# A change to a kernel

A Trainium2 kernel in Tile. Each change is traced through the code before it is run; then its result is given, and at the end why.

## The inputs

From the reference program:

~~~python
D_MODEL = 1024
BATCH = 1
SEQ = 256
DEPTH = 2
D_POOL = D_MODEL // 2
POOL_WINDOWS = (2, 4, 8, 16)
N_POOL_GROUPS = len(POOL_WINDOWS)
POOL_GROUP = D_POOL // N_POOL_GROUPS
D_ATTN = D_MODEL // 2
HEAD_DIM = 64
N_HEADS = D_ATTN // HEAD_DIM
DILATED_PATTERNS = ((128, 1), (512, 4), (2048, 16))
Q_BLOCK = 128
D_IN = D_POOL + 3 * D_ATTN
D_FF = 2816
N_EXPERTS = 8
TOP_K = 2
D_FF_EXPERT = 3584
EPS = 1e-6
N_DENSE = (DEPTH + 1) // 2
N_MOE = DEPTH // 2
kernel_name = "hybrid_pool_dilated_attn_moe_block"
_drawn_inputs = setup_inputs
def setup_inputs(seed: int = 0) -> dict:
    key = jax.random.key(seed)
    ks = jax.random.split(key, 20)
    f32 = jnp.float32
    nrm = lambda k, shape, fan_in: jax.random.normal(k, shape, f32) * (fan_in ** -0.5)
    gain = lambda k, shape: 1.0 + 0.05 * jax.random.normal(k, shape, f32)
    return {
        "x": jax.random.normal(ks[0], (BATCH, SEQ, D_MODEL), f32),
        "norm_mix": gain(ks[1], (DEPTH, D_MODEL)),
        "w_in": nrm(ks[2], (DEPTH, D_MODEL, D_IN), D_MODEL),
        "w_pool": nrm(ks[3], (DEPTH, N_POOL_GROUPS, POOL_GROUP, POOL_GROUP), POOL_GROUP),
        "pool_scale": gain(ks[4], (DEPTH, D_POOL)),
        "attn_gain": gain(ks[5], (DEPTH, D_ATTN)),
        "w_out": nrm(ks[6], (DEPTH, D_MODEL, D_MODEL), D_MODEL),
        "norm_ffn": gain(ks[7], (DEPTH, D_MODEL)),
        "ffn_wg": nrm(ks[8], (N_DENSE, D_MODEL, D_FF), D_MODEL),
        "ffn_wu": nrm(ks[9], (N_DENSE, D_MODEL, D_FF), D_MODEL),
        "ffn_wd": nrm(ks[10], (N_DENSE, D_FF, D_MODEL), D_FF),
        "w_router": nrm(ks[11], (N_MOE, D_MODEL, N_EXPERTS), D_MODEL),
        "moe_wg": nrm(ks[12], (N_MOE, N_EXPERTS, D_MODEL, D_FF_EXPERT), D_MODEL),
        "moe_wu": nrm(ks[13], (N_MOE, N_EXPERTS, D_MODEL, D_FF_EXPERT), D_MODEL),
        "moe_wd": nrm(ks[14], (N_MOE, N_EXPERTS, D_FF_EXPERT, D_MODEL), D_FF_EXPERT),
        "final_norm": gain(ks[15], (D_MODEL,)),
    }
def setup_inputs(seed=0):
    import zlib
    import numpy as np
    out = dict(_drawn_inputs(seed))
    spreads = {}
    factors = {}
    for name, (base, spread) in spreads.items():
        noise = np.random.default_rng([zlib.crc32(name.encode()), seed]).standard_normal(out[name].shape)
        drawn = base * np.exp(spread * noise) if base else spread * noise
        out[name] = __import__('jax').numpy.asarray(drawn.astype(out[name].dtype))
    for name, factor in factors.items():
        out[name] = (out[name] * factor).astype(out[name].dtype)
    return out
~~~

## The kernel

This version passes the check below. Parts that the changes do not touch are left out, as marked.

~~~python
from contextlib import ExitStack
import numpy as np
import concourse.bass as bass
import concourse.tile as tile
from concourse import mybir
from concourse.bass import ds
from concourse._compat import with_exitstack
F32 = mybir.dt.float32
F32R = mybir.dt.float32r
BF16 = mybir.dt.bfloat16
I32 = mybir.dt.int32
AF = mybir.ActivationFunctionType
ALU = mybir.AluOpType
EngineType = mybir.EngineType
AX = mybir.AxisListType
P = 128
SEQ = 256
NT = 2
D = 1024
NK = 8
DEPTH = 2
NH = 8
HD = 64
NG = 4
D_FF = 2816
NFU = D_FF // 256
NE = 8
D_FFE = 3584
NC_E = D_FFE // 512
EPS = 1e-6
NEG = -1e30
PIECE = 2048
VROW = NH * 65 + 64
PAD = 16
HALF = PIECE // 2
RAW_BUFS = 9
MORE_BUFS = 3
SPLIT_BUFS = 4
LOOKAHEAD = 2
NO = NE - 1
NN = 3
HP = P // 2
WIDE_AHEAD = 3
G_MIX = 0
G_FFN = 16
G_POOL = 32
G_ATTN = 40
G_END = 48
C_ID = 0
C_GAIN = 128
C_CT = C_GAIN + G_END
C_BIAS = C_CT + 384
C_INV = C_BIAS + 384
C_TRI = C_INV + 64
C_TIE = C_TRI + 128
C_FIN = C_CT
C_IOTA = C_FIN + D
C_END = C_IOTA + 128
@with_exitstack
def hybrid_kernel(ctx: ExitStack, tc: tile.TileContext, x_d, cst_d, fin_d, router_d,
                  wpool_d, win_d, wout_d, ffn_d, moe_d, out_d):
    nc = tc.nc
    const = ctx.enter_context(tc.tile_pool(name="const", bufs=1))
    ring = ctx.enter_context(tc.tile_pool(name="ring", bufs=RAW_BUFS))
    small = ctx.enter_context(tc.tile_pool(name="small", bufs=2))
    work = ctx.enter_context(tc.tile_pool(name="work", bufs=2))
    ps = ctx.enter_context(tc.tile_pool(name="ps", bufs=2, space=bass.MemoryType.PSUM))
    xs = const.tile([P, NT, D], F32, name="xs")
    cst = const.tile([P, C_END], F32, name="cst")
    router = const.tile([P, NK, NE], F32, name="router")
    nc.scalar.dma_start(cst[:, 0:C_CT], cst_d[:, 0:C_CT])
    nc.sync.dma_start(xs[:, 0, :], x_d[0:P, :])
    gains = cst[:, C_GAIN:C_GAIN + G_END]
    ident = cst[:, C_ID:C_ID + P]
    junk = const.tile([P, 512], BF16, name="junk")
    half = const.tile([P, 1], F32, name="half")
# ... lines 77 to 80 left out
    def nm(s):
        uid[0] += 1
        return f"{s}_{uid[0]}"
    def bank(tag, bufs):
        return ps.tile([P, 512], F32, tag=tag, name=nm("ps" + tag), bufs=bufs)
    def bank_a():
        return bank("A", 4)
    def bank_s():
        return bank("S", 2)
    def bank_t():
        return bank("T", 2)
    more = []
    turn = [0]
    def raw_tile():
        i = turn[0]
        turn[0] += 1
        if more and i % (RAW_BUFS + MORE_BUFS) >= RAW_BUFS:
            return more[0].tile([P, PIECE], F32, tag="more", name=nm("raw"), bufs=MORE_BUFS)
        return ring.tile([P, PIECE], F32, tag="raw", name=nm("raw"), bufs=RAW_BUFS)
    class Split:
        def __init__(self, src, whole=True, dmas=1):
            self.raw = raw_tile()
            n = PIECE // dmas
            for i in range(dmas):
                nc.sync.dma_start(self.raw[:, i * n:(i + 1) * n], src[..., i * n:(i + 1) * n])
            self.parts = [None, None]
            if whole:
                for i in range(2):
                    self.part(i)
        def part(self, i):
            hi = ring.tile([P, HALF], F32R, tag="hi", name=nm("hi"), bufs=SPLIT_BUFS)
            lo = ring.tile([P, HALF], F32R, tag="lo", name=nm("lo"), bufs=SPLIT_BUFS)
            v = self.raw[:, i * HALF:(i + 1) * HALF]
            nc.scalar.activation(hi, v, AF.Copy)
            nc.vector.tensor_tensor(lo, v, hi.bitcast(F32), op=ALU.subtract)
            self.parts[i] = (hi, lo)
        def at(self, c0, n):
            i, c = divmod(c0, HALF)
            return tuple(v[:, c:c + n] for v in self.parts[i])
    stage = Split
    def mm3(out, x, w, first, last, x_moves=False):
        for i, (a, b) in enumerate(((x[0], w[0]), (x[1], w[0]), (x[0], w[1]))):
            lhs, rhs = (b, a) if x_moves else (a, b)
            nc.tensor.matmul(out, lhs, rhs, start=first and i == 0, stop=last and i == 2)
    def sumsq(ss, i, src, n):
        nc.scalar.activation(junk, src, AF.Square, scale=n ** -0.5, accum_out=ss[:, i:i + 1])
    def rstd_to(out, ss, parts):
        mean = small.tile([P, 1], F32, tag="mean", name=nm("mean"), bufs=4)
        if parts == 2:
            nc.vector.tensor_scalar(mean, ss[:, 0:1], ss[:, 1:2], EPS, op0=ALU.add, op1=ALU.add)
        else:
            nc.vector.tensor_scalar(mean, ss[:, 0:1], EPS, None, op0=ALU.add)
        nc.gpsimd.tensor_tensor(out, mean, half, op=ALU.pow)
    def new_ss():
        return small.tile([P, 2], F32, tag="ss", name=nm("ss"), bufs=4)
    def split_evac(*parts):
        for hi, lo, src, g in parts:
            if g is None:
                nc.scalar.activation(hi, src, AF.Copy)
            else:
                nc.scalar.activation(hi, src, AF.Copy, scale=g)
        for hi, lo, src, g in parts:
            if g is None:
                nc.vector.tensor_tensor(lo, src, hi.bitcast(F32), op=ALU.subtract)
            else:
                nc.vector.scalar_tensor_tensor(lo, src, g, hi.bitcast(F32), op0=ALU.mult, op1=ALU.subtract)
    def gain(base, k):
        return gains[:, base + k:base + k + 1]
    def turned(src, nk, hi, lo, k0, t, gbase):
        for kb in range(0, nk, 4):
            pt = bank_t()
            for k in range(4):
                nc.tensor.transpose(pt[:, k * P:(k + 1) * P], src[:, (kb + k) * P:(kb + k + 1) * P], ident)
            for k in range(4):
                split_evac((hi[:, k0 + kb + k, t * P:(t + 1) * P], lo[:, k0 + kb + k, t * P:(t + 1) * P],
                            pt[:, k * P:(k + 1) * P], gain(gbase, kb + k)))
    class Norm:
        def __init__(self):
            self.r = small.tile([P, NT], F32, tag="r", name=nm("r"), bufs=2)
        def of(self, t):
            return self.r[:, t:t + 1]
        def add(self, t, acc, prev):
            for nb in range(2):
                v = xs[:, t, nb * 512:(nb + 1) * 512]
                if prev is None:
                    nc.vector.tensor_tensor(v, v, acc[nb, t], op=ALU.add)
                else:
                    nc.vector.scalar_tensor_tensor(v, acc[nb, t], prev.of(t), v, op0=ALU.mult, op1=ALU.add)
        def stats(self, t):
            ss = new_ss()
            for nb in range(2):
                sumsq(ss, nb, xs[:, t, nb * 512:(nb + 1) * 512], D)
            rstd_to(self.of(t), ss, 2)
        def spread(self, pool):
            bank = bank_t()
            one = pool.tile([P, P], F32, tag="one", name=nm("one"), bufs=1)
            nc.gpsimd.memset(one, 1.0)
            for t in range(NT):
                diag = pool.tile([P, P], F32, tag="diag", name=nm("diag"), bufs=2)
                nc.vector.tensor_scalar(diag, ident, self.of(t), None, op0=ALU.mult)
                nc.tensor.matmul(bank[:, t * P:(t + 1) * P], one, diag, start=True, stop=True)
            bc = pool.tile([P, SEQ], F32, tag="rbc", name=nm("rbc"), bufs=1)
            nc.vector.tensor_copy(bc, bank[:, 0:SEQ])
            return bc.unsqueeze(1).to_broadcast([P, 2, SEQ])
    def tok(hi, lo, k, t):
        return hi[:, k, t * P:(t + 1) * P], lo[:, k, t * P:(t + 1) * P]
    def hpair(pool):
        return (pool.tile([P, NK, SEQ], F32R, tag="hh", name=nm("hh"), bufs=2),
                pool.tile([P, NK, SEQ], F32R, tag="hl", name=nm("hl"), bufs=2))
    def mixer(l, pool, norm, hh, hl, early=None):
        wpool = pool.tile([P, NG, P], F32, tag="wpool", name=nm("wpool"), bufs=1)
        va = pool.tile([P, NT, VROW], F32, tag="va", name=nm("va"), bufs=1)
        nc.gpsimd.memset(va, 1.0)
        up = pool.tile([P, NG, PAD + SEQ], F32, tag="up", name=nm("up"), bufs=1)
        nc.gpsimd.memset(up[:, :, 0:PAD], 0.0)
        qT = pool.tile([P, 4, SEQ], F32, tag="qT", name=nm("qT"), bufs=1)
        kT = pool.tile([P, 4, SEQ], F32, tag="kT", name=nm("kT"), bufs=1)
        def proj_t(piece, evac):
            w = stage(win_d[l, piece])
            pb = bank_a()
            for cb in range(2):
                for k in range(NK):
                    mm3(pb[:, cb * 256:(cb + 1) * 256], (hh[:, k, :], hl[:, k, :]), w.at(k * 256 + cb * P, P),
                        k == 0, k == NK - 1, x_moves=True)
            evac(pb.rearrange("p (c t) -> p c t", c=2))
        def scores(h):
            r0 = (h % 2) * HD
            q = qT[r0:r0 + HD, h // 2, :]
            k = kT[r0:r0 + HD, h // 2, :]
            sb = bank_s()
            nc.tensor.matmul(sb[:, 0:384], identb, biasb, start=True, stop=False)
            nc.tensor.matmul(sb[:, 128:384], q[:, P:SEQ], k, start=False, stop=False)
            nc.tensor.matmul(sb[:, 0:128], q[:, 0:P], k[:, 0:P], start=False, stop=True)
            m = small.tile([P, 2], F32, tag="m", name=nm("m"), bufs=4)
            nc.vector.tensor_reduce(m[:, 0:1], sb[:, 0:128], axis=AX.X, op=ALU.max)
            nc.vector.tensor_reduce(m[:, 1:2], sb[:, 128:384], axis=AX.X, op=ALU.max)
            nm_ = small.tile([P, 2], F32, tag="nm", name=nm("nm"), bufs=4)
            nc.vector.tensor_tensor(nm_, m, negr, op=ALU.mult)
            p = pool.tile([P, 512], F32, tag="p", name=nm("p"), bufs=4)
            nc.scalar.activation(p[:, 0:128], sb[:, 0:128], AF.Exp, bias=nm_[:, 0:1], scale=norm.of(0))
            nc.scalar.activation(p[:, 128:384], sb[:, 128:384], AF.Exp, bias=nm_[:, 1:2], scale=norm.of(1))
            return p
        wv = early or [stage(win_d[l, i]) for i in range(2)]
        if l == 0:
            nc.sync.dma_start(cst[:, C_CT:C_END], cst_d[:, C_CT:C_END])
            nc.sync.dma_start(router, router_d)
        nc.sync.dma_start(wpool, wpool_d[l])
        for t in range(NT):
            vb = bank_a()
            for i in range(2):
                for k in range(4):
                    kk = 4 * i + k
                    mm3(vb, tok(hh, hl, kk, t), wv[i].at(k * 512, 512), kk == 0, kk == NK - 1)
            nc.scalar.activation(va[:, t, 0:NH * 65].rearrange("p (h c) -> p h c", c=65)[:, :, 0:HD],
                                 vb.rearrange("p (h c) -> p h c", c=HD), AF.Copy, scale=norm.of(t))
        identb = pool.tile([P, P], BF16, tag="identb", name=nm("identb"), bufs=1)
        nc.vector.tensor_copy(identb, ident)
        biasb = pool.tile([P, 384], BF16, tag="biasb", name=nm("biasb"), bufs=1)
        nc.vector.tensor_copy(biasb, cst[:, C_BIAS:C_BIAS + 384])
        negr = small.tile([P, NT], F32, tag="negr", name=nm("negr"), bufs=2)
        nc.vector.tensor_scalar(negr, norm.r, -1.0, None, op0=ALU.mult)
        rbc = norm.spread(pool)
        probs = []
        for hb in range(2):
            proj_t(2 + 2 * hb, lambda v: nc.scalar.activation(qT[:, 2 * hb:2 * hb + 2, :], v, AF.Copy, scale=HD ** -0.5))
            proj_t(3 + 2 * hb, lambda v: nc.vector.tensor_tensor(kT[:, 2 * hb:2 * hb + 2, :], v, rbc, op=ALU.mult))
            for h in range(4 * hb, 4 * hb + 4):
                probs.append(scores(h))
        y = [pool.tile([P, D], F32, tag="xn", name=nm("y"), bufs=2) for t in range(NT)]
        for h in range(NH):
            pt = bank_t()
            for j in range(3):
                src = probs[h][:, (0, 128, 256)[j]:(0, 128, 256)[j] + P]
                nc.tensor.transpose(pt[:, j * P:(j + 1) * P], src, ident)
            pm = pool.tile([P, 384], F32, tag="pm", name=nm("pm"), bufs=2)
            nc.vector.tensor_tensor(pm, pt[:, 0:384], cst[:, C_CT:C_CT + 384], op=ALU.mult)
            pv = bank_s()
            nc.tensor.matmul(pv[:, 0:P], pm[:, 0:P], va[:, 0, h * 65:h * 65 + P], start=True, stop=True)
            nc.tensor.matmul(pv[:, P:2 * P], pm[:, P:2 * P], va[:, 0, h * 65:h * 65 + P], start=True, stop=False)
            nc.tensor.matmul(pv[:, P:2 * P], pm[:, 2 * P:3 * P], va[:, 1, h * 65:h * 65 + P], start=False, stop=True)
            rd = small.tile([P, 2], F32, tag="rd", name=nm("rd"), bufs=4)
            pvt = pv[:, 0:2 * P].rearrange("p (t c) -> p t c", t=NT)
            nc.vector.reciprocal(rd, pvt[:, :, HD])
            for t in range(NT):
                nc.vector.tensor_scalar(y[t][:, 512 + h * HD:512 + (h + 1) * HD], pvt[:, t, 0:HD], rd[:, t:t + 1],
                                        None, op0=ALU.mult)
        yh, yl = hpair(pool)
        dT = up[:, :, PAD:]
        def y_part(k0, t, src, gbase):
            part = y[t][:, k0 * P:k0 * P + 512]
            ss = new_ss()
            sumsq(ss, 0, src, 512)
            r = small.tile([P, 1], F32, tag="ry", name=nm("ry"), bufs=4)
            rstd_to(r, ss, 1)
            nc.vector.tensor_scalar(part, src, r, None, op0=ALU.mult)
            turned(part, 4, yh, yl, k0, t, gbase)
        for g2 in range(2):
            gs = slice(2 * g2, 2 * g2 + 2)
            proj_t(6 + g2, lambda v: nc.vector.tensor_tensor(up[:, gs, PAD:], v, rbc, op=ALU.mult))
            cur = up[:, gs, :]
            for step in range(2 * g2 + 2):
                sh = 1 << step
                lo = 2 * sh - 1
                n = 1 if step == 2 * g2 + 1 else 2
                nxt = pool.tile([P, 2, PAD + SEQ], F32, tag=f"win{step % 2}", name=nm("win"), bufs=1)
                nc.vector.tensor_tensor(nxt[:, 2 - n:, lo:], cur[:, 2 - n:, lo:],
                                        cur[:, 2 - n:, lo - sh:PAD + SEQ - sh], op=ALU.add)
                cur = nxt
                if step < 2 * g2:
# ... lines 290 to 292 left out
                head = pool.tile([P, PAD], F32, tag="head", name=nm("head"), bufs=2)
                nc.vector.tensor_tensor(head, win[:, PAD:2 * PAD],
                                        cst[:, C_INV + g * PAD:C_INV + (g + 1) * PAD], op=ALU.mult)
                nc.vector.tensor_tensor(dT[:, g, 0:PAD], head, up[:, g, PAD:2 * PAD], op=ALU.subtract)
                nc.vector.scalar_tensor_tensor(dT[:, g, PAD:], win[:, 2 * PAD:], 1.0 / (2 * sh),
                                               up[:, g, 2 * PAD:], op0=ALU.mult, op1=ALU.subtract)
        for t in range(NT):
            y_part(4, t, y[t][:, 512:D], G_ATTN + l * 4)
        acc = {(nb, t): bank_a() for t in range(NT) for nb in range(2)}
        def out_proj(kh, nb, t, w):
            for k in range(4):
                kk = 4 * kh + k
                mm3(acc[nb, t], tok(yh, yl, kk, t), w.at(k * 512, 512), kk == 4, kk == 3)
        for t in range(NT):
            zb = bank_t()
            for g in range(NG):
                nc.tensor.matmul(zb[:, g * P:(g + 1) * P], dT[:, g, t * P:(t + 1) * P], wpool[:, g, :],
                                 start=True, stop=True)
            y_part(0, t, zb, G_POOL + l * 4)
        for nb in range(2):
# ... lines 313 to 317 left out
    def dense_ffn(l, i, pool, norm, hh, hl):
        acc = {(nb, t): bank_a() for t in range(NT) for nb in range(2)}
        def gated(a, ub):
            nc.vector.tensor_tensor(a, a, ub, op=ALU.mult)
            return a
        def a_tile(n):
            return work.tile([P, 512], F32, tag="a", name=nm("a"), bufs=2)[:, 0:n]
        def parted(a):
            ah = pool.tile([P, 512], F32R, tag="p", name=nm("ah"), bufs=4)
            al = pool.tile([P, 512], F32R, tag="p", name=nm("al"), bufs=4)
            split_evac((ah, al, a, None))
            return ah, al
        def first_unit():
            ws = [stage(ffn_d[i, 0, n]) for n in range(2)]
            tb = bank_t()
            for t in range(NT):
                gu = bank_s()
                for n in range(2):
                    for k in range(NK):
                        mm3(gu[:, n * 256:(n + 1) * 256], tok(hh, hl, k, t), ws[n].at(k * 256, 256),
                            k == 0, k == NK - 1)
                a = a_tile(256)
                nc.scalar.activation(a, gu[:, 0:256], AF.Silu, scale=norm.of(t))
                gated(a, gu[:, 256:512])
                for cb in range(2):
                    nc.tensor.transpose(tb[:, cb * 256 + t * P:cb * 256 + (t + 1) * P], a[:, cb * P:(cb + 1) * P],
                                        ident)
            return parted(tb)
        def up_unit(j):
            banks = []
            for n in range(2):
                w = stage(ffn_d[i, j, n])
                b = bank_s()
                for cb in range(2):
                    for k in range(NK):
                        mm3(b[:, cb * 256:(cb + 1) * 256], (hh[:, k, :], hl[:, k, :]), w.at(k * 256 + cb * P, P),
                            k == 0, k == NK - 1, x_moves=True)
                banks.append(b)
            a = a_tile(512)
            nc.vector.tensor_tensor(a.rearrange("p (c t) -> p c t", c=2), banks[0].rearrange("p (c t) -> p c t", c=2),
                                    rbc, op=ALU.mult)
            nc.scalar.activation(a, a, AF.Silu)
            return parted(gated(a, banks[1]))
        def down_part(j, parts, w, t):
            for kk in range(2):
                c = kk * 256 + t * P
                for nb in range(2):
                    mm3(acc[nb, t], (parts[0][:, c:c + P], parts[1][:, c:c + P]), w.at(kk * D + nb * 512, 512),
                        j == 0 and kk == 0, j == NFU - 1 and kk == 1)
        prev = first_unit()
        rbc = norm.spread(pool)
        for j in range(1, NFU):
            parts = up_unit(j)
# ... lines 371 to 378 left out
    def handover(pool, gbase, acc=None, close=None, prev=None):
        norm = Norm()
        hh, hl = hpair(pool)
        for t in range(NT):
            if close is not None:
                close(t)
                norm.add(t, acc, prev)
            turned(xs[:, t, :], NK, hh, hl, 0, t, gbase)
            norm.stats(t)
        return norm, hh, hl
    def moe(l, pool, acc, close):
        hnh = pool.tile([P, NT, D], F32R, tag="hnh", name="hnh", bufs=1)
        hnl = pool.tile([P, NT, D], F32R, tag="hnl", name="hnl", bufs=1)
        logits = pool.tile([P, NT, NE], F32, tag="logits", name="logits", bufs=1)
        sel = pool.tile([P, NT, NE], BF16, tag="sel", name="sel", bufs=1)
        tie = cst[:, C_TIE:C_TIE + 64].rearrange("p (e j) -> p e j", j=NE)
        norm = Norm()
        grouter = pool.tile([P, NK, NE], F32, tag="grouter", name="grouter", bufs=1)
        nc.vector.tensor_tensor(grouter, router, gains[:, G_FFN + l * NK:G_FFN + (l + 1) * NK].unsqueeze(2)
                                .to_broadcast([P, NK, NE]), op=ALU.mult)
        trib = pool.tile([P, P], BF16, tag="trib", name="trib", bufs=1)
        nc.gpsimd.tensor_copy(trib, cst[:, C_TRI:C_TRI + P])
        oneb = pool.tile([P, P], BF16, tag="oneb", name="oneb", bufs=1)
        nc.gpsimd.memset(oneb, 1.0)
        def route(t):
            xn = xs[:, t, :]
            lb = bank_s()
            for kb in range(0, NK, 4):
                pt = bank_t()
                for k in range(4):
                    nc.tensor.transpose(pt[:, k * P:(k + 1) * P], xn[:, (kb + k) * P:(kb + k + 1) * P], ident)
                hk = work.tile([P, 512], F32, tag="a", name=nm("hk"), bufs=2)
                if kb:
# ... lines 412 to 414 left out
                for k in range(4):
                    nc.tensor.matmul(lb[0:NE, 0:P], grouter[:, kb + k, :], hk[:, k * P:(k + 1) * P],
                                     start=kb + k == 0, stop=kb + k == NK - 1)
            norm.stats(t)
            lt = pool.tile([NE, P], F32, tag="lt", name=nm("lt"), bufs=2)
            nc.vector.tensor_copy(lt, lb[0:NE, 0:P])
            lb2 = bank_s()
            nc.tensor.transpose(lb2[:, 0:NE], lt, ident[0:NE, 0:NE])
            nc.vector.tensor_scalar(logits[:, t, :], lb2[:, 0:NE], norm.of(t), None, op0=ALU.mult)
            shape = [P, NE, NE]
            l_e = logits[:, t, :].unsqueeze(2).to_broadcast(shape)
            l_j = logits[:, t, :].unsqueeze(1).to_broadcast(shape)
            gt = pool.tile(shape, F32, tag="gt", name=nm("gt"), bufs=2)
            eq = pool.tile(shape, F32, tag="eq", name=nm("eq"), bufs=2)
            nc.vector.tensor_tensor(eq, l_j, l_e, op=ALU.is_equal)
            nc.vector.tensor_tensor(gt, l_j, l_e, op=ALU.is_gt)
            nc.vector.tensor_tensor(eq, eq, tie, op=ALU.mult)
            nc.vector.tensor_tensor(gt, gt, eq, op=ALU.add)
            rank = pool.tile([P, NE], F32, tag="rank", name=nm("rank"), bufs=2)
            nc.vector.tensor_reduce(rank, gt, axis=AX.X, op=ALU.add)
            nc.vector.tensor_scalar(sel[:, t, :], rank, 1.5, None, op0=ALU.is_lt)
            split_evac((hnh[:, t, :], hnl[:, t, :], xn, None))
        for t in range(NT):
            close(t)
            norm.add(t, acc, None)
            route(t)
        cb = bank_s()
        nc.tensor.matmul(cb[:, 0:8], trib, sel[:, 0, :], start=True, stop=True)
        nc.tensor.matmul(cb[:, 8:16], oneb, sel[:, 0, :], start=True, stop=False)
        nc.tensor.matmul(cb[:, 8:16], trib, sel[:, 1, :], start=False, stop=True)
        slot = pool.tile([P, NT, NE], F32, tag="slot", name="slot", bufs=1)
        nc.vector.tensor_tensor(slot, sel, cb[:, 0:16].rearrange("p (t e) -> p t e", e=NE), op=ALU.mult)
        class Group:
            def __init__(self, wide, narrow=None):
                self.wide, self.narrow = wide, narrow
                self.n = P if narrow is None else P + HP
                self.pm = pool.tile([P, NT, 2 * P], F32R, tag="pm", name=nm("pm"), bufs=2)
                self.rslot = pool.tile([P, 2], F32, tag="rslot", name=nm("rslot"), bufs=3)
                self.banks = {}
                wide.group, wide.col = self, 0
                wide.xg = [pool.tile([P, NK, P], F32R, tag=tag, name=nm(tag), bufs=2) for tag in ("xh", "xl")]
                if narrow is not None:
                    narrow.group, narrow.col = self, 1
                    narrow.xg = pool.tile([P, NK, HP], F32, tag="xs", name=nm("xn"), bufs=2)
            def mask(self, i):
                t, col = i % NT, i // NT
                if col == 0:
                    nc.vector.tensor_scalar(self.pm[:, t, 0:P], cst[:, C_IOTA:C_IOTA + P], self.wide.slot_col(t),
                                            None, op0=ALU.is_equal)
                elif self.narrow is not None:
                    nc.vector.tensor_scalar(self.pm[:, t, P:2 * P].rearrange("p (b s) -> p b s", b=2),
                                            cst[:, C_IOTA:C_IOTA + HP].unsqueeze(1).to_broadcast([P, 2, HP]),
                                            self.narrow.slot_col(t), None, op0=ALU.is_equal)
            def gather(self, j):
                bank = self.banks[j] = bank_t()
                for i in range(2):
                    k = 2 * j + i
                    n = 0
                    for part in (hnh, hnl):
                        for t in range(NT):
                            nc.tensor.matmul(bank[:, i * 256:i * 256 + self.n], part[:, t, k * P:(k + 1) * P],
                                             self.pm[:, t, 0:self.n], start=n == 0, stop=n == 3)
                            n += 1
            def evac(self, j):
                bank = self.banks.pop(j)
                parts = []
                for i in range(2):
                    k = 2 * j + i
                    g = gain(G_FFN + l * NK, k)
                    parts.append((self.wide.xg[0][:, k, :], self.wide.xg[1][:, k, :], bank[:, i * 256:i * 256 + P], g))
                    if self.narrow is not None:
                        nc.scalar.activation(self.narrow.xg[:, k, :], bank[:, i * 256 + P:i * 256 + P + HP], AF.Copy,
                                             scale=g)
                split_evac(*parts)
            def gather_scale(self):
                self.rb = bank_t()
                for col in range(1 if self.narrow is None else 2):
                    for t in range(NT):
                        nc.tensor.matmul(self.rb[:, col:col + 1], self.pm[:, t, col * P:(col + 1) * P].bitcast(F32),
                                         norm.of(t), start=t == 0, stop=t == NT - 1)
            def evac_scale(self):
                n = 1 if self.narrow is None else 2
                nc.vector.tensor_copy(self.rslot[:, 0:n], self.rb[:, 0:n])
        class Job:
            def __init__(self, src, slot_col, gate_col):
                self.src, self.slot_col, self.gate_col = src, slot_col, gate_col
                self.y = None
                self.banks = {}
            def scale(self):
                return self.group.rslot[:, self.col:self.col + 1]
            def turn_mask(self):
                self.tb = bank_t()
                for t in range(NT):
                    nc.tensor.transpose(self.tb[:, t * P:(t + 1) * P],
                                        self.group.pm[:, t, self.col * P:(self.col + 1) * P].bitcast(F32), ident)
            def evac_mask(self):
                self.pT = pool.tile([P, NT * P], F32R, tag=self.kind + "pT", name=nm("pT"), bufs=1)
                nc.scalar.activation(self.pT, self.tb[:, 0:NT * P], AF.Copy)
            def evac_y(self, nb):
                yh = pool.tile([P, 512], F32R, tag="ah", name=nm("yh"), bufs=2)
                yl = pool.tile([P, 512], F32R, tag="al", name=nm("yl"), bufs=2)
                split_evac((yh, yl, self.y[nb], None))
                self.yp[nb] = yh, yl
            def add(self, nb, t):
                xv = xs[:, t, nb * 512:(nb + 1) * 512]
                nc.vector.scalar_tensor_tensor(xv, self.banks.pop((nb, t)), self.gate_col(t), xv, op0=ALU.mult, op1=ALU.add)
# ... lines 521 to 523 left out
            def start(self):
                self.y = [bank_s() for nb in range(2)]
                self.yp = {}
            def evac(self, nb):
                self.evac_y(nb)
            def scatter(self, nb, t):
                b = self.banks[nb, t] = bank_s()
                for i in range(2):
                    nc.tensor.matmul(b, self.pT[:, t * P:(t + 1) * P], self.yp[nb][i], start=i == 0, stop=i == 1)
# ... lines 533 to 535 left out
            def start(self):
                self.y = [bank_a()]
                self.yp = {}
            def evac(self, nb):
                if nb == 0:
                    self.evac_y(0)
            def scatter(self, nb, t):
                b = self.banks[nb, t] = bank_a()
                rows = slice(nb * HP, (nb + 1) * HP)
                for i in range(2):
                    nc.tensor.matmul(b, self.pT[rows, t * P:(t + 1) * P], self.yp[0][i][rows, :], start=i == 0, stop=i == 1)
        class Chunk:
            def __init__(self, job, c):
                self.job, self.c = job, c
                self.n = 512 if job.splits else 256
            def silu(self):
                self.a = work.tile([P, 512], F32, tag="a", name=nm("a"), bufs=2)[:, 0:self.n]
                nc.scalar.activation(self.a, self.g[:, 0:self.n], AF.Silu, scale=self.job.scale())
            def gate_up(self):
                nc.vector.tensor_tensor(self.a, self.a, self.u[:, 0:self.n], op=ALU.mult)
            def turn(self):
                self.tb = bank_t()
                for j in range(self.n // P):
                    nc.tensor.transpose(self.tb[:, j * P:(j + 1) * P], self.a[:, j * P:(j + 1) * P], ident)
            def evac(self):
                if self.job.splits:
                    self.ah = pool.tile([P, 512], F32R, tag="ah", name=nm("ah"), bufs=2)
                    self.al = pool.tile([P, 512], F32R, tag="al", name=nm("al"), bufs=2)
                    split_evac((self.ah, self.al, self.tb, None))
                else:
                    self.aT = pool.tile([P, 256], F32, tag="aT", name=nm("aT"), bufs=1)
                    nc.vector.tensor_copy(self.aT, self.tb[:, 0:256])
# ... lines 568 to 596 left out
        def run(items, gathers):
# ... lines 598 to 607 left out
            def at(s, f, *a):
                before.setdefault(s, []).append((f, a))
            def then(s, f, *a):
                after.setdefault(s, []).append((f, a))
# ... lines 612 to 644 left out
            def fetch(s):
                kind, n, h = steps[s]
                if h % 2 == 0:
                    i = {"g": 0, "u": 2, "d": 4}[kind] + h // 2
                    pieces[s] = pieces[s + 1] = Split(chunks[n].job.src(chunks[n].c, i), whole=False)
                if chunks[n].job.splits:
                    pieces[s].part(h % 2)
            for s in range(LOOKAHEAD):
                fetch(s)
            for s in range(max(end, *before, *after) + 1):
                if s + LOOKAHEAD < end:
                    fetch(s + LOOKAHEAD)
# ... lines 657 to 674 left out
            for t in range(NT):
                for nb in range(2):
                    job.scatter(nb, t)
                    job.add(nb, t)
                final_stats(t)
        first = Wide(lambda c, i: moe_d[0, c, i], lambda t: slot[:, t, 0:1], lambda t: gate[:, t, 0:1])
# ... lines 681 to 689 left out
        for t in range(NT):
            nc.tensor.matmul(nb_[:, 0:NE], oneb, sel[:, t, :], start=t == 0, stop=t == NT - 1)
        counts = pool.tile([P, NE], F32, tag="counts", name="counts", bufs=1)
        nc.vector.tensor_copy(counts, nb_[:, 0:NE])
# ... lines 694 to 696 left out
        less = pool.tile(shape7, F32, tag="less", name="less", bufs=1)
        same = pool.tile(shape7, F32, tag="same", name="same", bufs=1)
        nc.vector.tensor_tensor(less, c_j, c_e, op=ALU.is_lt)
        nc.vector.tensor_tensor(same, c_j, c_e, op=ALU.is_equal)
        nc.vector.tensor_tensor(same, same, tie[:, 1:NE, 1:NE], op=ALU.mult)
        nc.vector.tensor_tensor(less, less, same, op=ALU.add)
        order = pool.tile([P, NO], F32, tag="order", name="order", bufs=1)
        nc.vector.tensor_reduce(order, less, axis=AX.X, op=ALU.add)
        iota0 = pool.tile([P, NO], F32, tag="iota0", name="iota0", bufs=1)
        nc.vector.tensor_scalar(iota0, cst[:, C_IOTA:C_IOTA + NO], -1.0, None, op0=ALU.add)
        place = pool.tile(shape7, F32, tag="place", name="place", bufs=1)
        nc.vector.tensor_tensor(place, order.unsqueeze(1).to_broadcast(shape7), iota0.unsqueeze(2).to_broadcast(shape7),
                                op=ALU.is_equal)
        def placed(out, v):
            tmp = pool.tile(shape7, F32, tag="placed", name=nm("placed"), bufs=2)
            nc.vector.tensor_tensor(tmp, place, v.unsqueeze(1).to_broadcast(shape7), op=ALU.mult)
            nc.vector.tensor_reduce(out, tmp, axis=AX.X, op=ALU.add)
        which = pool.tile([P, NO], F32, tag="which", name="which", bufs=1)
        placed(which, cst[:, C_IOTA:C_IOTA + NO])
        which_i = pool.tile([P, NO], I32, tag="which_i", name="which_i", bufs=1)
        nc.vector.tensor_copy(which_i, which)
        slot_o = pool.tile([P, NT, NO], F32, tag="slot_o", name="slot_o", bufs=1)
        for t in range(NT):
            placed(slot_o[:, t, :], slot[:, t, 1:NE])
        gate = pool.tile([P, NT, NE], F32, tag="gate", name="gate", bufs=1)
        mx = pool.tile([P, NT], F32, tag="mx", name="mx", bufs=1)
        nc.vector.tensor_reduce(mx, logits, axis=AX.X, op=ALU.max)
        dif = pool.tile([P, NT, NE], F32, tag="dif", name="dif", bufs=1)
        nc.vector.tensor_tensor(dif, logits, mx.unsqueeze(2).to_broadcast([P, NT, NE]), op=ALU.subtract)
        nc.scalar.activation(dif, dif, AF.Exp)
        nc.vector.tensor_tensor(dif, dif, sel, op=ALU.mult)
        den = pool.tile([P, NT], F32, tag="den", name="den", bufs=1)
        nc.vector.tensor_reduce(den, dif, axis=AX.X, op=ALU.add)
        rden = pool.tile([P, NT], F32, tag="rden", name="rden", bufs=1)
        nc.vector.reciprocal(rden, den)
        nc.vector.tensor_tensor(rden, rden, norm.r, op=ALU.mult)
        nc.vector.tensor_tensor(gate, dif, rden.unsqueeze(2).to_broadcast([P, NT, NE]), op=ALU.mult)
        gate_o = pool.tile([P, NT, NO], F32, tag="gate_o", name="gate_o", bufs=1)
        for t in range(NT):
            placed(gate_o[:, t, :], gate[:, t, 1:NE])
        room = pool.tile([P, NE], F32, tag="room", name="room", bufs=1)
        nc.vector.memset(room[:, 0:1], float(P))
        nc.vector.tensor_scalar(room[:, 1:NE], order, NN - 0.5, float(HP - P), op0=ALU.is_lt, op1=ALU.mult)
        nc.vector.tensor_scalar(room[:, 1:NE], room[:, 1:NE], float(P), None, op0=ALU.add)
        for t in range(NT):
            nc.vector.tensor_tensor(slot[:, t, 1:NE], slot[:, t, 1:NE], room[:, 1:NE], op=ALU.subtract)
        nc.vector.tensor_tensor(counts, counts, room, op=ALU.subtract)
        nc.vector.tensor_scalar(counts, counts, 0.0, None, op0=ALU.max)
        most = pool.tile([P, 1], F32, tag="most", name="most", bufs=1)
        nc.vector.tensor_reduce(most, counts, axis=AX.X, op=ALU.max)
        most_i = pool.tile([P, 1], I32, tag="most_i", name="most_i", bufs=1)
        nc.vector.tensor_copy(most_i, most)
        nc.gpsimd.dma_start(fin, fin_d.partition_broadcast(P))
        def ordered(kind, r):
            held = []
            def src(c, i):
                if not held:
                    held.append(nc.values_load(which_i[0:1, r:r + 1], engines=[EngineType.SP], min_val=1, max_val=NE - 1,
                                               skip_runtime_bounds_check_because="the place of one of seven experts"))
                return moe_d[ds(held[0], 1), c, i].rearrange("a p d -> p (a d)")
            return kind(src, lambda t: slot_o[:, t, r:r + 1], lambda t: gate_o[:, t, r:r + 1])
        narrow = [ordered(Narrow, r) for r in range(NN)]
        wide = [first] + [ordered(Wide, r) for r in range(NN, NO)]
# ... lines 760 to 762 left out
        rest = wc[WIDE_AHEAD:]
        for i, item in enumerate(sc):
            lo, hi = (len(rest) * j // (len(sc) - 1) for j in (i - 1, i)) if i else (0, 0)
            items += rest[lo:hi] + [item]
# ... lines 767 to 770 left out
        with tc.manual_schedule(engines={EngineType.PE, EngineType.DVE, EngineType.Activation}):
            run(items, gathers)
        n_most = nc.values_load(most_i[0:1, 0:1], min_val=0, max_val=SEQ,
                                skip_runtime_bounds_check_because="a count of the 256 tokens")
        with tc.If(n_most > 0):
            nc.vector.tensor_scalar(slot[:, :, 0], slot[:, :, 0], float(P), None, op0=ALU.subtract)
            with tc.For_i(0, NE) as e:
                cnt = small.tile([P, 1], I32, tag="cnt", name="cnt")
                nc.vector.tensor_copy(cnt, counts[:, ds(e, 1)])
                n_e = nc.values_load(cnt[0:1, 0:1], min_val=0, max_val=SEQ,
                                     skip_runtime_bounds_check_because="a count of the 256 tokens")
                with tc.If(n_e > 0):
                    sg_ = small.tile([P, 2, NT], F32, tag="slot_gate", name="slot_gate")
# ... lines 784 to 797 left out
            for t in range(NT):
                final_stats(t)
    fin = cst[:, C_FIN:C_FIN + D]
    rfin = const.tile([P, NT], F32, name="rfin")
    def final_stats(t):
        ss = new_ss()
        for nb in range(2):
            sumsq(ss, nb, xs[:, t, nb * 512:(nb + 1) * 512], D)
        rstd_to(rfin[:, t:t + 1], ss, 2)
    with tc.tile_pool(name="dense", bufs=2) as pool:
        early = [stage(win_d[0, 0], dmas=2)]
        nc.sync.dma_start(xs[:, 1, :], x_d[P:SEQ, :])
        early.append(stage(win_d[0, 1], dmas=2))
        norm, *h = handover(pool, G_MIX)
        acc, close = mixer(0, pool, norm, *h, early)
        norm, *h = handover(pool, G_FFN, acc, close)
        acc, close = dense_ffn(0, 0, pool, norm, *h)
        norm, *h = handover(pool, G_MIX + NK, acc, close, norm)
        acc, close = mixer(1, pool, norm, *h)
    with tc.tile_pool(name="moe", bufs=2, reuse_waits="tile") as pool, \
            tc.tile_pool(name="more", bufs=MORE_BUFS, reuse_waits="tile") as extra:
        more.append(extra)
        moe(1, pool, acc, close)
    with tc.tile_pool(name="fin", bufs=4) as pool:
        for t in range(NT):
            for nb in range(2):
                cols = slice(nb * 512, (nb + 1) * 512)
                o = pool.tile([P, 512], F32, tag="o", name=nm("o"))
                nc.vector.scalar_tensor_tensor(o, xs[:, t, cols], rfin[:, t:t + 1], fin[:, cols],
                                               op0=ALU.mult, op1=ALU.mult)
                nc.sync.dma_start(out_d[t * P:(t + 1) * P, cols], o)
def _constants():
    c = np.zeros((P, C_END), np.float32)
    i = np.arange(P)
    c[:, C_ID:C_ID + P] = np.eye(P)
    def mult(q, k):
        d = q - k
        n = (d <= 128).astype(np.int64) + (d % 4 == 0) + (d % 16 == 0)
        return np.where(d >= 0, n, 0)
    for j, (q0, k0) in enumerate(((0, 0), (P, 0), (P, P))):
        m = mult(q0 + i[:, None], k0 + i[None, :])
        c[:, C_CT + j * P:C_CT + (j + 1) * P] = m.T
        c[:, C_BIAS + j * P:C_BIAS + (j + 1) * P] = np.where(m > 0, 0.0, NEG)
    c[:, C_IOTA:C_IOTA + P] = i + 1
    c[:, C_TRI:C_TRI + P] = i[:, None] <= i[None, :]
    e = np.arange(NE)
    c[:, C_TIE:C_TIE + 64] = (e[None, :] < e[:, None]).reshape(-1)
    for g in range(NG):
        c[:, C_INV + g * PAD:C_INV + (g + 1) * PAD] = 1.0 / np.minimum(np.arange(PAD) + 1, 2 << g)
    return c
def _by_k(w, k0, nk, c0, ncol):
    return w[k0 * P:(k0 + nk) * P, c0:c0 + ncol].reshape(nk, P, ncol).transpose(1, 0, 2).reshape(P, nk * ncol)
def _layout(a):
    f = {n: np.asarray(v) for n, v in a.items()}
    cols = lambda v: v.reshape(-1, P).T
    win = np.empty((DEPTH, 8, P, PIECE), np.float32)
    wout = np.empty((DEPTH, 4, P, PIECE), np.float32)
    for l in range(DEPTH):
        w = f["w_in"][l]
        for n, c0 in ((2, 512), (3, 1024), (4, 768), (5, 1280), (6, 0), (7, 256)):
            win[l, n] = _by_k(w, 0, NK, c0, 256)
        for i in range(2):
            win[l, i] = _by_k(w, 4 * i, 4, 1536, 512)
        for kh in range(2):
            for nb in range(2):
                wout[l, 2 * kh + nb] = _by_k(f["w_out"][l], 4 * kh, 4, nb * 512, 512)
    nd = f["ffn_wg"].shape[0]
    ffn = np.empty((nd, NFU, 3, P, PIECE), np.float32)
    for i in range(nd):
        for j in range(NFU):
            ffn[i, j, 0] = _by_k(f["ffn_wg"][i], 0, NK, j * 256, 256)
            ffn[i, j, 1] = _by_k(f["ffn_wu"][i], 0, NK, j * 256, 256)
            ffn[i, j, 2] = _by_k(f["ffn_wd"][i], 2 * j, 2, 0, D)
    moe = np.empty((NE, NC_E, 6, P, PIECE), np.float32)
    for n, key in enumerate(("moe_wg", "moe_wu")):
        w = f[key][0].reshape(NE, 2, 4, P, NC_E, 512)
        moe[:, :, 2 * n:2 * n + 2] = w.transpose(0, 4, 1, 3, 2, 5).reshape(NE, NC_E, 2, P, PIECE)
    w = f["moe_wd"][0].reshape(NE, NC_E, 2, 2, P, D)
    moe[:, :, 4:6] = w.transpose(0, 1, 2, 4, 3, 5).reshape(NE, NC_E, 2, P, PIECE)
    cst = _constants()
    cst[:, C_GAIN:C_GAIN + G_END] = np.concatenate(
        [cols(f[n]) for n in ("norm_mix", "norm_ffn", "pool_scale", "attn_gain")], axis=1)
    return {
        "x": f["x"].reshape(SEQ, D),
        "cst": cst,
        "fin": f["final_norm"],
        "router": f["w_router"][0].reshape(NK, P, NE).transpose(1, 0, 2),
# ... lines 885 to 890 left out
def kernel(**inputs):
    import concourse.bacc as bacc
    from concourse.bass_utils import run_bass_kernel_spmd
    nc = bacc.Bacc("TRN2", target_bir_lowering=False, num_devices=1)
    arrays, args = {}, []
    for name, v in _layout(inputs).items():
        v = np.ascontiguousarray(v)
        arrays[f"in_{name}"] = v
        args.append(nc.dram_tensor(f"in_{name}", v.shape, mybir.dt.from_np(v.dtype), kind="ExternalInput").ap())
    args.append(nc.dram_tensor("out", (SEQ, D), F32, kind="ExternalOutput").ap())
    with tile.TileContext(nc) as tc:
        hybrid_kernel(tc, *args)
    r = run_bass_kernel_spmd(nc, [arrays], core_ids=[0])
    return r.results[0]["out"].reshape(1, SEQ, D)
~~~

## The check

Each version is built for the chip and then run in the instruction-level simulator with its race detector on. The run must end, and the outputs must be finite and agree with the reference within bounds. A version can fail by a data race, a semaphore race, a deadlock, NaN or inf, wrong values, a read of memory that it has not written, or a refusal by the build. The simulator fills memory that was never written with NaN and refuses most reads of bytes that still belong to an earlier tile. Tile gives a tile its slot at its first write; tiles of one tag take their slots in the order in which the code first writes them, while other ready work may be reordered; a deadlock over slots is found when the kernel is built.

## Change 1, to the kernel above

~~~diff
--- before.py
+++ after.py
@@ -203,23 +203,25 @@
                     mm3(pb[:, cb * 256:(cb + 1) * 256], (hh[:, k, :], hl[:, k, :]), w.at(k * 256 + cb * P, P),
                         k == 0, k == NK - 1, x_moves=True)
             evac(pb.rearrange("p (c t) -> p c t", c=2))
-        def scores(h):
-            r0 = (h % 2) * HD
-            q = qT[r0:r0 + HD, h // 2, :]
-            k = kT[r0:r0 + HD, h // 2, :]
-            sb = bank_s()
-            nc.tensor.matmul(sb[:, 0:384], identb, biasb, start=True, stop=False)
-            nc.tensor.matmul(sb[:, 128:384], q[:, P:SEQ], k, start=False, stop=False)
-            nc.tensor.matmul(sb[:, 0:128], q[:, 0:P], k[:, 0:P], start=False, stop=True)
-            m = small.tile([P, 2], F32, tag="m", name=nm("m"), bufs=4)
-            nc.vector.tensor_reduce(m[:, 0:1], sb[:, 0:128], axis=AX.X, op=ALU.max)
-            nc.vector.tensor_reduce(m[:, 1:2], sb[:, 128:384], axis=AX.X, op=ALU.max)
-            nm_ = small.tile([P, 2], F32, tag="nm", name=nm("nm"), bufs=4)
-            nc.vector.tensor_tensor(nm_, m, negr, op=ALU.mult)
-            p = pool.tile([P, 512], F32, tag="p", name=nm("p"), bufs=4)
-            nc.scalar.activation(p[:, 0:128], sb[:, 0:128], AF.Exp, bias=nm_[:, 0:1], scale=norm.of(0))
-            nc.scalar.activation(p[:, 128:384], sb[:, 128:384], AF.Exp, bias=nm_[:, 1:2], scale=norm.of(1))
-            return p
+        def scores(h0):
+            banks = [bank_s() for i in range(2)]
+            for c0, q0, k1 in ((0, P, SEQ), (SEQ, 0, P)):
+                for i in range(2):
+                    q, k = (v[i * HD:(i + 1) * HD, h0 // 2, :] for v in (qT, kT))
+                    nc.tensor.matmul(banks[i][:, c0:c0 + k1], q[:, q0:q0 + P], k[:, 0:k1], start=True, stop=True)
+            for i in range(2):
+                sb = banks[i]
+                s = pool.tile([P, 384], F32, tag="s", name=nm("s"), bufs=2)
+                m = small.tile([P, 2], F32, tag="m", name=nm("m"), bufs=4)
+                for j, c in enumerate((slice(0, 256), slice(256, 384))):
+                    nc.vector.tensor_tensor_reduce(s[:, c], sb[:, c], cst[:, C_BIAS:C_BIAS + 384][:, c], 1.0, NEG,
+                                                   ALU.add, ALU.max, m[:, j:j + 1])
+                nm_ = small.tile([P, 2], F32, tag="nm", name=nm("nm"), bufs=4)
+                nc.vector.tensor_tensor(nm_, m, negr, op=ALU.mult)
+                p = pool.tile([P, 512], F32, tag="p", name=nm("p"), bufs=4)
+                nc.scalar.activation(p[:, 0:256], s[:, 0:256], AF.Exp, bias=nm_[:, 0:1], scale=norm.of(1))
+                nc.scalar.activation(p[:, 256:384], s[:, 256:384], AF.Exp, bias=nm_[:, 1:2], scale=norm.of(0))
+                probs.append(p)
         wv = early or [stage(win_d[l, i]) for i in range(2)]
         if l == 0:
             nc.sync.dma_start(cst[:, C_CT:C_END], cst_d[:, C_CT:C_END])
@@ -233,24 +235,21 @@
                     mm3(vb, tok(hh, hl, kk, t), wv[i].at(k * 512, 512), kk == 0, kk == NK - 1)
             nc.scalar.activation(va[:, t, 0:NH * 65].rearrange("p (h c) -> p h c", c=65)[:, :, 0:HD],
                                  vb.rearrange("p (h c) -> p h c", c=HD), AF.Copy, scale=norm.of(t))
-        identb = pool.tile([P, P], BF16, tag="identb", name=nm("identb"), bufs=1)
-        nc.vector.tensor_copy(identb, ident)
-        biasb = pool.tile([P, 384], BF16, tag="biasb", name=nm("biasb"), bufs=1)
-        nc.vector.tensor_copy(biasb, cst[:, C_BIAS:C_BIAS + 384])
         negr = small.tile([P, NT], F32, tag="negr", name=nm("negr"), bufs=2)
-        nc.vector.tensor_scalar(negr, norm.r, -1.0, None, op0=ALU.mult)
+        for t in range(NT):
+            nc.vector.tensor_scalar(negr[:, 1 - t:2 - t], norm.of(t), -1.0, None, op0=ALU.mult)
         rbc = norm.spread(pool)
         probs = []
         for hb in range(2):
             proj_t(2 + 2 * hb, lambda v: nc.scalar.activation(qT[:, 2 * hb:2 * hb + 2, :], v, AF.Copy, scale=HD ** -0.5))
             proj_t(3 + 2 * hb, lambda v: nc.vector.tensor_tensor(kT[:, 2 * hb:2 * hb + 2, :], v, rbc, op=ALU.mult))
-            for h in range(4 * hb, 4 * hb + 4):
-                probs.append(scores(h))
+            for h in range(4 * hb, 4 * hb + 4, 2):
+                scores(h)
         y = [pool.tile([P, D], F32, tag="xn", name=nm("y"), bufs=2) for t in range(NT)]
         for h in range(NH):
             pt = bank_t()
             for j in range(3):
-                src = probs[h][:, (0, 128, 256)[j]:(0, 128, 256)[j] + P]
+                src = probs[h][:, (256, 0, 128)[j]:(256, 0, 128)[j] + P]
                 nc.tensor.transpose(pt[:, j * P:(j + 1) * P], src, ident)
             pm = pool.tile([P, 384], F32, tag="pm", name=nm("pm"), bufs=2)
             nc.vector.tensor_tensor(pm, pt[:, 0:384], cst[:, C_CT:C_CT + 384], op=ALU.mult)
@@ -835,9 +834,10 @@
         n = (d <= 128).astype(np.int64) + (d % 4 == 0) + (d % 16 == 0)
         return np.where(d >= 0, n, 0)
     for j, (q0, k0) in enumerate(((0, 0), (P, 0), (P, P))):
+        b = C_BIAS + (256, 0, 128)[j]
         m = mult(q0 + i[:, None], k0 + i[None, :])
         c[:, C_CT + j * P:C_CT + (j + 1) * P] = m.T
-        c[:, C_BIAS + j * P:C_BIAS + (j + 1) * P] = np.where(m > 0, 0.0, NEG)
+        c[:, b:b + P] = np.where(m > 0, 0.0, NEG)
     c[:, C_IOTA:C_IOTA + P] = i + 1
     c[:, C_TRI:C_TRI + P] = i[:, None] <= i[None, :]
     e = np.arange(NE)
~~~

### Trace

1. Hunks in order.
 - `scores(h0)` handles two heads. It takes two tag-S banks and issues four matmuls with `start=True, stop=True`. A new tile `s` [P,384] F32 (tag "s", bufs=2) is written by `tensor_tensor_reduce`, which also writes columns of `m`. The exps read `s`, the query block order is reversed, and `probs` is appended inside.
 - `identb` and `biasb` are removed. `negr` is written by column, in reverse.
 - The call loop steps by 2.
 - Transpose sources become columns (256, 0, 128).
 - `_constants` moves the bias blocks to offsets (256, 0, 128).

2. Matmul indices. For `(c0,q0,k1)=(0,128,256)` the output is columns 0:256, queries 128..255 against keys 0..255. For `(256,0,128)` it is columns 256:384, queries 0..127 against keys 0..127. `h0` takes 0, 2 in the first half and 4, 6 in the second, so `h0 // 2` is 0, 1, 2, 3. `i*HD` gives the partition start 0 or 64, matching the old `(h % 2) * HD`. For h=5 this means h0=4, i=1, chunk 2, rows 64:128, as before. Chunks 2 and 3 are written by the second `proj_t` pair before h0=4. The output is 384 fp32 = 1536 B, inside one 2 KiB bank.

3. Does the second `start=True` destroy columns 0:256? The Trainium skill's PSUM page says `first_mm` clears written bits over the whole bank and quadrants, not data. Nothing accumulates on columns 0:256 afterwards. Every column is written once and then only read by VectorE, so the lost bits matter to nothing.

4. Do the alternating row tiles collide? i=0 uses array rows 0..63 and i=1 uses rows 64..127, so neighbours on TensorE may run at once. The same page calls two row tiles writing one bank a collision. Here `banks[0]` receives only i=0 and `banks[1]` only i=1, and two live tiles hold distinct banks. The next pair reuses a bank only after VectorE has read the previous tile, which itself waited for its matmuls. The old code put a 128-row bias matmul and a 64-row matmul in one bank, and that mix is gone.

5. Bias layout. `_constants` with j=0 (q0=0, k0=0) goes to 256, j=1 (128,0) to 0, and j=2 (128,128) to 128. Score columns 0:128 hold (queries 128.., keys 0..), 128:256 hold (128..,128..), 256:384 hold (0..,0..). All three agree. The block still spans C_BIAS..C_BIAS+384, so C_INV is not overwritten. The `C_CT` write keeps the order j.

6. Who writes the bias before the first read? For l=0, `nc.sync.dma_start(cst[:, C_CT:C_END], ...)` stands after `wv` and before every `scores` call, so Tile records the dependency. For l=1 the bytes must still be bias. `C_FIN = C_CT`, so `nc.gpsimd.dma_start(fin, ...)` overwrites them, but it is coded in `moe`, after mixer 1. The bias is now read directly from `cst` instead of from an early copy. The `cst` tile is one tracked tile, and the mask multiply already reads its neighbouring C_CT columns later than the scores do. The write after read is therefore ordered.

7. The new instruction. `tensor_tensor_reduce(s[:, c], sb[:, c], bias[:, c], 1.0, NEG, ALU.add, ALU.max, m[:, j:j+1])` is read as out = (sb + bias)·1.0, with a maximum seeded by -1e30 into `m`. It has one PSUM input and one SBUF input, so the limit of one PSUM tensor input holds. Shapes: c is 0:256 or 256:384, all [128,256] or [128,128] fp32, and the accumulator is [P,1] fp32. Its argument order and exact seed rule are not shown in the printed code, and the Trainium skill does not say. The positional values fit a scale and an initial value. Every query has a diagonal key with bias 0, so the true maximum is an ordinary number far above -1e30. Both columns of `m` are written, j=0 and j=1, before `nm_`.

8. Signs and scales. t=0 writes `negr[:, 1:2]` = -r0 and t=1 writes `negr[:, 0:1]` = -r1. `m[:,0]` covers queries 128..255, so `nm_[:,0] = -r1*m`, and its exp uses `scale=norm.of(1)` with that bias. Column 1 pairs r0 with `norm.of(0)`. kT was already multiplied by `rbc`, the key factor, so each exponent is r_q·(s - m), at most about zero. Masked entries give exp of roughly -1e30, which is 0 and finite. The removed identity matmul's bf16 constants fed nothing else in the printed mixer.

9. Transposes. j=0 reads 256:384, the (0,0) block; j=1 reads 0:128, the (128,0) block; j=2 reads 128:256, the (128,128) block. These match CT blocks j and the operands of `pv`: `pm[:,0:P]` with va 0 for t=0, then `pm[:,P:2P]` with va 0 and `pm[:,2P:3P]` with va 1 for t=1. `p` columns 384:512 stay unwritten and unread.

10. Slots: can eight `p` tiles with four slots lock? p4 needs the transposes of head 0, coded later but free to move ahead. They need only T banks and `ident`. pm(0) and pm(1) fill their two slots, then pt(2) and pt(3) hold two T banks, so four heads' `p` tiles can be released without any `pv`. p4..p7 then fit, and `pv(0)` follows the last score bank in tag S. The count is sufficient and does not change with pairing.

11. Does the new chain close a cycle? Banks of heads 0 and 1 are freed by VectorE into s0 and s1. s2 needs the exps of s0 into p0; s4 needs those of s2 into p2; s6 needs those of s4 into p4, which waits on the transposes of head 0 from step 10. Those transposes need neither S nor "s". Score banks are now released before the exp, a shorter hold. First writes go `banks[0]`, `banks[1]`, in allocation order. `m` and `nm` have four slots and end with local readers. No cycle remains.

12. Space, in bytes per partition.
 - Dense pool: h pairs 32768, wpool 2048, va 4672, up 4352, qT and kT 8192, p 8192, xn 8192, pm 3072, win 4352, head 128, one 512, diag 1024, rbc 1024, s 3072; total 81600.
 - Ring 73728+32768 = 106496.
 - Const 8192+5312+256+1024+64 = 14848.
 - Work 4096, small about 1024.
 - The sum is 208064 against about 212,800 usable, a margin of about 4,700. The net growth is 3072-1024 = 2048. The printed tiles fit.

13. Python scope. `probs = []` is bound in `mixer` before the first call, so the closure finds it. The generator for `q, k` is consumed at once with the current `i`. `cst[:, C_BIAS:C_BIAS + 384][:, c]` slices twice over valid ranges.

14. Weighing. Block order, gain columns, bank sharing and slot counts all agree. The riskiest access is the fused add-and-max from PSUM with its seed and accumulator, closed by the `slice(0, 256), slice(256, 384)` loop that fills both `s` and both `m` columns. The residual risk is the builder's signature for it. The forecast is a pass.

Verdict before the run: it passes the check (chance of passing: 85 in 100).

### Result

The version passed the check. It also gave the right result on a Trainium2 chip.

## Why change 1 passed

A near version read memory that it had not written, or went out of bounds:

~~~text
RuntimeError: Attempt to read data for psum tensor psS_47_370 (id: 10) accessed memory that's uninitialized
~~~

From that version to this one:

~~~diff
--- before.py
+++ after.py
@@ -206,8 +206,8 @@
         def scores(h0):
             banks = [bank_s() for i in range(2)]
-            for q0, k1 in ((P, SEQ), (0, P)):
+            for c0, q0, k1 in ((0, P, SEQ), (SEQ, 0, P)):
                 for i in range(2):
                     q, k = (v[i * HD:(i + 1) * HD, h0 // 2, :] for v in (qT, kT))
-                    nc.tensor.matmul(banks[i][:, P - q0:P - q0 + k1], q[:, q0:q0 + P], k[:, 0:k1], start=True, stop=True)
+                    nc.tensor.matmul(banks[i][:, c0:c0 + k1], q[:, q0:q0 + P], k[:, 0:k1], start=True, stop=True)
             for i in range(2):
                 sb = banks[i]
~~~

The easiest place to break is the column placement of the two score matmuls, because the bias is no longer accumulated into the bank. The removed `nc.tensor.matmul(sb[:, 0:384], identb, biasb, start=True, stop=False)` had written all 384 columns; now the two score matmuls alone must cover them. `for c0, q0, k1 in ((0, P, SEQ), (SEQ, 0, P))` gives 0:256 and 256:384, exactly what `slice(0, 256), slice(256, 384)` reads.

The near version used `P - q0:P - q0 + k1`. For q0=128, k1=256 that is 0:256; for q0=0, k1=128 it is 128:256. The second matmul overwrote the late queries' scores against keys 128..255, and 256:384 was never written. The message names a tag-S tile, "psS_47_370", with "uninitialized" memory. The reader is likely the `tensor_tensor_reduce` over 256:384, since the message names no instruction.

The deciding rule, that every PSUM column read must first be written, comes from the check's text and the message. The second `start=True` is harmless: the PSUM skill page says it clears written bits, not data, and nothing accumulates afterwards. `_constants` (256, 0, 128), the reversed `negr` and the transpose sources (256, 0, 128) all use the same block order.

The trace in hindsight. Step 2 decided it: it computed the outputs as 0:256 and 256:384, and step 5 matched the bias blocks to them. Step 3 rightly dismissed the bit clearing, and step 8 paired column 0 with r1 and column 1 with r0. Recounted: dense pool 81600, ring 106496, const 14848, work 4096 and small 1024 make 208064, leaving about 4,700 of about 212,800; growth is 3072 - 1024 = 2048. Step 7 rested on a guess at the argument order and seed of `tensor_tensor_reduce`; the passed build, the check and the chip result settle that the call is accepted and gives right values. Step 10's slot count for `p` is settled as buildable by the pass. Step 12 covers printed tiles of the dense phase and relies on left-out lines adding none that matter.

To carry over. When a change removes a matmul that had covered a whole PSUM range, compute each remaining matmul's output columns for every loop value and check that together they cover every column the next engine reads, without overlap where each has `start=True`.
